# A change to a kernel

A Trainium2 kernel in Tile. Each change is traced through the code before it is run; then its result is given, and at the end why.

## The inputs

From the reference program:

~~~python
D_MODEL = 2048
BATCH = 1
SEQ = 256
DEPTH = 2
GRID_W = 64
HEAD_DIM = 128
N_HEADS = 16
N_KV = 4
GROUP = N_HEADS // N_KV
Q_WIDTH = N_HEADS * HEAD_DIM
KV_WIDTH = N_KV * HEAD_DIM
AXIS_DIM = HEAD_DIM // 2
ROPE_THETA = 10000.0
Q_BLOCK = 128
N_FOURIER_GROUPS = 4
FOURIER_GROUP_DIM = 256
F_WIDTH = N_FOURIER_GROUPS * FOURIER_GROUP_DIM
IN_WIDTH = Q_WIDTH + 2 * KV_WIDTH + F_WIDTH
N_BRANCHES = 2
MEM_TOKENS = 256
X_HEADS = 4
X_HEAD_DIM = 128
X_WIDTH = X_HEADS * X_HEAD_DIM
D_FF = 5632
CONV_WIDTH = 3
EPS = 1e-6
kernel_name = "hybrid_gqa_fourier_memxattn_convffn_encoder"
_drawn_inputs = setup_inputs
def setup_inputs(seed: int = 0) -> dict:
    key = jax.random.key(seed)
    ks = jax.random.split(key, 24)
    L = DEPTH
    def dense(k, shape, fan_in):
        return jax.random.normal(k, shape, jnp.float32) * (fan_in ** -0.5)
    def gain(k, shape):
        return 1.0 + 0.02 * jax.random.normal(k, shape, jnp.float32)
    return {
        'x': jax.random.normal(ks[0], (BATCH, SEQ, D_MODEL), jnp.float32),
        'mem': jax.random.normal(ks[1], (BATCH, MEM_TOKENS, D_MODEL), jnp.float32),
        'mix_pre_g': gain(ks[2], (L, D_MODEL)),
        'w_in': dense(ks[3], (L, D_MODEL, IN_WIDTH), D_MODEL),
        'q_norm_g': gain(ks[4], (L, HEAD_DIM)),
        'k_norm_g': gain(ks[5], (L, HEAD_DIM)),
        'w_attn_o': dense(ks[6], (L, Q_WIDTH, D_MODEL), Q_WIDTH),
        'w_four_o': dense(ks[7], (L, F_WIDTH, D_MODEL), F_WIDTH),
        'w_gate': dense(ks[8], (L, D_MODEL, N_BRANCHES * D_MODEL), D_MODEL),
        'b_gate': 0.01 * jax.random.normal(ks[9], (L, N_BRANCHES * D_MODEL), jnp.float32),
        'w_mix_o': dense(ks[10], (L, D_MODEL, D_MODEL), D_MODEL),
        'mix_post_g': gain(ks[11], (L, D_MODEL)),
        'xa_pre_g': gain(ks[12], (L, D_MODEL)),
        'mem_norm_g': gain(ks[13], (L, D_MODEL)),
        'w_xq': dense(ks[14], (L, D_MODEL, X_WIDTH), D_MODEL),
        'w_xkv': dense(ks[15], (L, D_MODEL, 2 * X_WIDTH), D_MODEL),
        'w_xo': dense(ks[16], (L, X_WIDTH, D_MODEL), X_WIDTH),
        'xa_post_g': gain(ks[17], (L, D_MODEL)),
        'ffn_pre_g': gain(ks[18], (L, D_MODEL)),
        'w_up': dense(ks[19], (L, D_MODEL, 2 * D_FF), D_MODEL),
        'conv_w': dense(ks[20], (L, CONV_WIDTH, 2 * D_FF), CONV_WIDTH),
        'conv_b': 0.01 * jax.random.normal(ks[21], (L, 2 * D_FF), jnp.float32),
        'w_down': dense(ks[22], (L, D_FF, D_MODEL), D_FF),
        'ffn_post_g': gain(ks[23], (L, D_MODEL)),
    }
def setup_inputs(seed=0):
    import zlib
    import numpy as np
    out = dict(_drawn_inputs(seed))
    spreads = {}
    factors = {'q_norm_g': 8.0,
     'k_norm_g': 8.0,
     'b_gate': 8.0,
     'mix_post_g': 2.939,
     'xa_pre_g': 3.614,
     'xa_post_g': 3.38,
     'ffn_pre_g': 2.933,
     'conv_b': 6.088,
     'ffn_post_g': 4.243}
    for name, (base, spread) in spreads.items():
        noise = np.random.default_rng([zlib.crc32(name.encode()), seed]).standard_normal(out[name].shape)
        drawn = base * np.exp(spread * noise) if base else spread * noise
        out[name] = __import__('jax').numpy.asarray(drawn.astype(out[name].dtype))
    for name, factor in factors.items():
        out[name] = (out[name] * factor).astype(out[name].dtype)
    return out
~~~

## The kernel

This version passes the check below. Parts that the changes do not touch are left out, as marked.

~~~python
from contextlib import ExitStack
from itertools import chain
import numpy as np
import concourse.bass as bass
import concourse.tile as tile
from concourse import mybir
from concourse._compat import with_exitstack
F32 = mybir.dt.float32
F32R = mybir.dt.float32r
AF = mybir.ActivationFunctionType
ALU = mybir.AluOpType
AX = mybir.AxisListType
PSUM = bass.MemoryType.PSUM
P = 128
D = 2048
T = 256
L = 2
KT = D // P
# ... lines 19 to 21 left out
DFF = 5632
NQ = 4
QK = DFF // P // NQ
EPS = 1e-6
UW = 2048
HW = 1024
EARLY = 2
O_MIXPRE, O_MIXPOST, O_XAPRE, O_MEMG, O_XAPOST, O_FFNPRE, O_FFNPOST = range(0, 112, 16)
O_BG, O_CW0, O_CW1, O_CW2, O_CB, O_QG, O_KG, NPAR = 112, 144, 232, 320, 408, 496, 497, 498
C_ID, C_COS, C_SIN, NCON = 0, 128, 384, 640
C_T1, C_CC, C_SC, NDFT = 0, 512, 1024, 1536
@with_exitstack
def encoder(ctx: ExitStack, tc: tile.TileContext, t, out):
    nc = tc.nc
    def pool(name, bufs=1, **kw):
        return ctx.enter_context(tc.tile_pool(name=name, bufs=bufs, **kw))
    cp = pool("const")
# ... lines 39 to 45 stand in the diff
    ps_pt = pool("ps_pt", 1, space=PSUM)
    ps_pv = pool("ps_pv", 1, space=PSUM)
    ones = cp.tile([P, P], F32, tag="ones", name="ones")
    nc.vector.memset(ones, 1.0)
    sides = cp.tile([P, 2], F32, tag="sides", name="sides")
    nc.vector.memset(sides, 0.0)
    for a in range(2):
        nc.vector.memset(sides[a * 64 : (a + 1) * 64, a : a + 1], 1.0)
    eps_t = cp.tile([P, 1], F32, tag="eps", name="eps_t")
    nc.vector.memset(eps_t, EPS)
    zero_t = cp.tile([P, 2], F32, tag="zero", name="zero_t")
    nc.vector.memset(zero_t, 0.0)
    con = cp.tile([P, NCON], F32, tag="con", name="con")
    ident = con[:, C_ID : C_ID + P]
    cos_t = con[:, C_COS : C_COS + T]
# ... lines 61 to 69 stand in the diff
        return t2.tile([P, 2, T], dt, tag="t2", name=name)
    def psum(name):
        return ps_mm.tile([P, 512], F32, tag="mm", name=name)
    def psum_pv(name):
        return ps_pv.tile([P, 512], F32, tag="pv", name=name)
# ... lines 75 to 81 stand in the diff
        def __init__(self, src, n=UW, cuts=None):
            self.cuts = cuts or [(c, min(HW, n - c)) for c in range(0, n, HW)]
            self.loaded = [load(src[:, c : c + m], m) for c, m in self.cuts]
            self.parts = []
        def split(self, pieces=2):
            i = len(self.parts)
# ... lines 88 to 94 stand in the diff
            i = max(i for i, (c, _) in enumerate(self.cuts) if c <= col)
            hi, lo = self.parts[i]
            c = col - self.cuts[i][0]
            return hi[:, c : c + width], lo[:, c : c + width]
    def unit(src, n=UW):
        w = Unit(src, n)
        w.split()
        return w
    def block(ps, w, col, a, first, last):
        hi, lo = w(col)
        nc.tensor.matmul(ps, hi, a, start=first, stop=False, skip_group_check=True)
        nc.tensor.matmul(ps[:, :T], lo, a[:, 0:T], start=False, stop=last, skip_group_check=True)
    def block_merged(ps, w, col, a, first, last):
        hi, lo = w(col)
        for i, (x, y) in enumerate(((hi, a[:, :T]), (hi, a[:, T:]), (lo, a[:, :T]))):
            nc.tensor.matmul(ps[:, :T], x, y, start=first and i == 0, stop=last and i == 2)
    def flat(a, kt):
        return a[:, kt].rearrange("p s n -> p (s n)")
    def ws_chunk(src, A, nkt, name="ws", blk=block, between=None):
        w = unit(src, nkt * P)
        ps = psum(name)
        for k in range(nkt):
            blk(ps, w, k * P, flat(A, k), k == 0, k == nkt - 1)
            if k == 8 and between is not None:
                between()
        return ps
    def ko_ws(src, A, dst):
        w = Unit(src[0])
        w.split(1)
        yield
        w.split()
        yield
        pss = [psum(f"ko{j}") for j in range(4)]
        for g in range(4):
            ahead = unit(src[g + 1]) if g < 3 else None
            yield
            for k in range(4):
                kt = 4 * g + k
                for j in range(4):
                    block_merged(pss[j], w, k * 512 + j * P, flat(A, kt), kt == 0, kt == KT - 1)
            w = ahead
            if g == 3:
                for j in range(4):
                    nc.scalar.copy(dst[j], pss[j][:, :T])
            yield
    def ko_as(src, A, pss, w0=None):
# ... lines 141 to 146 left out
        for g in range(4):
            ahead = unit(src[g + 1]) if g < 3 else None
            yield
            for k in range(4):
                kt = 4 * g + k
                hi, lo = w(k * 512, 512)
                for j in range(2):
                    ah = A[:, kt, 0, j * P : (j + 1) * P]
                    al = A[:, kt, 1, j * P : (j + 1) * P]
# ... lines 156 to 160 left out
    def run(gen):
        for _ in gen:
            pass
    def merge(ps, dst):
        b = tmp1("half")
        nc.scalar.copy(b, ps[:, T : 2 * T])
        nc.vector.tensor_add(dst, ps[:, :T], b)
    def split(src, dst):
        nc.scalar.copy(dst[:, 0], src)
        nc.vector.tensor_sub(dst[:, 1], src, dst[:, 0].bitcast(F32))
    def scaled_split(src, gain, dst):
        hi, lo = dst if isinstance(dst, list) else (dst[:, 0], dst[:, 1])
        nc.scalar.activation(hi, src, AF.Copy, scale=gain)
        return nc.vector.scalar_tensor_tensor(
            out=lo, in0=src, scalar=gain, in1=hi.bitcast(F32), op0=ALU.mult, op1=ALU.subtract
# ... lines 176 to 182 stand in the diff
            self.waiting = []
        def add(self, src):
            pair = len(src.shape) == 3
            if self.n < 2 and not (self.n and pair):
                sq = self.acc if pair else self.acc[:, self.n]
            else:
                sq = tmp2("sq") if pair else tmp1("sq1")
            nc.scalar.activation(sq, src, AF.Square)
            if 1 < self.n < self.ahead:
                acc = self.acc if pair else self.acc[:, self.n % 2]
                nc.gpsimd.tensor_add(acc, acc, sq)
            self.n += 2 if pair else 1
            if self.n == self.ahead:
                nc.gpsimd.tensor_add(self.acc[:, 0], self.acc[:, 0], self.acc[:, 1])
                self.waiting.append((self.acc[:, 0], self.n))
            elif self.n > self.ahead:
                self.waiting += [(sq[:, 0], 1), (sq[:, 1], 1)] if pair else [(sq, 1)]
        def flush(self):
            if self.seen == 0 and self.waiting:
                nc.tensor.matmul(self.ps[:, 0:2], ones, zero_t, start=True, stop=False, skip_group_check=True)
            for a, n in self.waiting:
                self.seen += n
                for j in range(2):
                    nc.tensor.matmul(
                        self.ps[:, j : j + 1],
                        a[:, j * P : (j + 1) * P],
                        ones[:, 0:1],
                        start=False,
                        stop=self.seen == KT,
                        skip_group_check=True,
                    )
            self.waiting = []
    def rstd(ps):
        s = sm.tile([P, 2], F32, tag="std_t", name="std_t")
        root = nc.scalar.activation(s, ps[:, 0:2], AF.Sqrt, scale=1.0 / D, bias=eps_t)
        r = sm.tile([P, 2], F32, tag="rstd_t", name="rstd_t")
        nc.vector.reciprocal(r, s)
        return r, root
    def spread(r, ps):
        n = r.shape[1]
        for j in range(n):
            dg = sm.tile([P, P], F32, tag="dg", name="dg", bufs=2)
            i = nc.vector.tensor_scalar_mul(dg, ident, r[:, j : j + 1])
            nc.tensor.matmul(ps[:, j * P : (j + 1) * P], ones, dg, start=True, stop=True, skip_group_check=True)
        return i
    def rsqrt(v, name):
        shape = list(v.shape)
        r = sm.tile(shape, F32, tag=f"{name}_r", name="r", bufs=1)
        nc.scalar.activation(r, v, AF.Sqrt)
        nc.vector.reciprocal(r, r)
        a = sm.tile(shape, F32, tag=f"{name}_a", name="a", bufs=1)
        nc.vector.scalar_tensor_tensor(out=a, in0=v, scalar=-0.5, in1=r, op0=ALU.mult, op1=ALU.mult)
        nc.vector.tensor_mul(a, a, r)
        nc.vector.scalar_tensor_tensor(out=r, in0=a, scalar=1.5, in1=r, op0=ALU.add, op1=ALU.mult)
        return r
    def sqrt_ahead(src):
# ... lines 239 to 301 stand in the diff
            passes = [(q[0], k[0]), (q[0], k[1]), (q[1], k[0])] if isinstance(q, list) else [(q, k)]
            for i, (a, b) in enumerate(passes):
                nc.tensor.matmul(sc[:, j], a[:, j * P : (j + 1) * P], b, start=i == 0, stop=i == len(passes) - 1)
        mx = sm.tile([P, 2], F32, tag="mx", name="mx")
        nc.vector.tensor_reduce(mx, sc, axis=AX.X, op=ALU.max)
        nb = sm.tile([P, 2], F32, tag="nb", name="nb")
        nc.vector.scalar_tensor_tensor(out=nb, in0=mx, scalar=-1.0, in1=qs, op0=ALU.mult, op1=ALU.mult)
        e = tmp2("e")
        su = sm.tile([P, 2], F32, tag="su", name="su")
        for j in range(2):
            nc.scalar.activation(
                e[:, j], sc[:, j], AF.Exp, scale=qs[:, j : j + 1], bias=nb[:, j : j + 1], accum_out=su[:, j : j + 1]
# ... lines 314 to 319 left out
    def att_out(h, e, v, o):
        pt = psum_pt("pt").rearrange("p (k n) -> p k n", k=2)
# ... lines 322 to 325 left out
        et = [tmp2("et", F32R), tmp2("et_lo", F32R)] if parted else [tmp2("et")]
# ... lines 327 to 339 left out
    def gains_of(p_, g0):
        return [p_[:, g0 + k : g0 + k + 1] for k in range(KT)]
    class Rows:
        def __init__(self, name):
            self.tiles = [big.tile([P, 8, 2, T], F32R, tag=tag, name=name) for tag in ("C", "D")]
        def __getitem__(self, key):
            return self.tiles[key[1] // 8][(key[0], key[1] % 8) + key[2:]]
    def operand(name):
        return big.tile([P, KT, 2, T], F32R, tag="A", name=name)
    sqrt_ahead(eps_t)
    par = pars[0]
    nc.sync.dma_start(par[:, :O_MIXPOST], t["par"][0][:, :O_MIXPOST])
    load_x(0, 2)
    w0 = Unit(t["w_vu"][0, 0, 0], cuts=[(0, 512), (512, 512), (1024, HW)])
    load_x(2, 2)
    nc.sync.dma_start(par[:, O_MIXPOST:], t["par"][0][:, O_MIXPOST:])
    A = operand("A_mix")
    pss_v = []
    feed = ko_as(t["w_vu"][0, 0], A, pss_v, w0)
    gains = gains_of(par, O_MIXPRE)
    sums = Sums("acc_x", psum_pt("ps_pre"), KT)
# ... lines 361 to 375 stand in the diff
    for l in range(L):
        kv = big.tile([P, 2, 8, T], F32R, tag="C", name="kv")
        k_hl = kv[:, 0].rearrange("p (k s) n -> p k s n", s=2)
        v_hl = [kv[:, 1, c : c + 4].rearrange("p (k a) n -> p k (a n)", k=2) for c in (0, 4)]
        kug = big.tile([P, 16, T], F32, tag="D", name="kug")
        k_r, early_gates = kug[:, 0:4], kug[:, 12 : 12 + 2 * EARLY]
        u_s = kug[:, 4:12].rearrange("p (k a) n -> p k (a n)", k=2)
        O = big.tile([P, NH, 2, T], F32R, tag="B", name="O")
        hb = sm.tile([P, 2 * KT], F32, tag="hb", name="hb", bufs=1)
        nc.vector.tensor_scalar_mul(hb, par[:, O_BG : O_BG + 2 * KT], 0.5)
        def token_major(pss, dst):
            for j in range(2):
                nc.scalar.activation(dst[:, j], pss[j], AF.Copy, scale=pre.t[:, j : j + 1])
        pss = []
# ... lines 390 to 396 stand in the diff
        token_major(pss, u_s[:, :, 0:512])
        pss = []
        run(ko_as(t["w_vu"][l, 2], A, pss))
        pre.everywhere()
        token_major(pss, u_s[:, :, 512:1024])
        def rope(raw, g, dst):
            x2 = tmp2("x2")
            for a, b in ((0, 32), (32, 0), (64, 96), (96, 64)):
                nc.scalar.activation(x2[a : a + 32], raw[b : b + 32], AF.Copy, scale=par[b : b + 32, g : g + 1])
            nc.vector.scalar_tensor_tensor(
                out=dst, in0=raw, scalar=par[:, g : g + 1], in1=cos_t[:, None, :].to_broadcast([P, 2, T]),
# ... lines 408 to 411 left out
        def heads(w, i, n, g, dst):
            raw = tmp2("raw")
# ... lines 414 to 417 left out
            sq = tmp2("hsq")
# ... lines 419 to 422 left out
            if dst is None:
                dst = tmp2("q")
# ... lines 425 to 445 left out
        before = None
        for j, n, g, dst, w0 in pairs:
# ... lines 448 to 455 left out
            if n is qs and j in (2, 4):
# ... lines 457 to 459 left out
                kk = k_r[:, i : i + 2]
# ... lines 461 to 466 left out
        F = big.tile([P, 8, 2, T], F32R, tag="F", name="F")
        def tokens(g):
            ab = tmp2("ab")
            ps = psum("dft1")
            for c in range(2):
                for k in range(2):
                    nc.tensor.matmul(
                        ps[:, c * T : (c + 1) * T],
                        u_s[:, k, (2 * g + c) * P : (2 * g + c + 1) * P],
                        dft_s[:, k],
                        start=k == 0,
                        stop=k == 1,
                    )
            nc.scalar.copy(ab.rearrange("p a n -> p (a n)"), ps)
            return ab
# ... lines 482 to 536 left out
        before = None
        for h in range(NH + 1):
# ... lines 539 to 547 left out
            parts = [lambda kt, j=j, p=p: p[:, kt, j * P : (j + 1) * P] for p in v_hl]
            before = att_out(h, e, parts, O) if h < NH else None
        run(early)
        def merged(c):
            a = tmp1("ao")
            merge(ws_chunk(t["w_ao"][l, c], O, KT, name="a"), a)
            nc.vector.scalar_tensor_tensor(out=a, in0=gates[c][0], scalar=1.0, in1=a, op0=ALU.add, op1=ALU.mult)
            nc.vector.tensor_add(a, a, gates[c][1])
            return a
        M = Rows("M")
        for c in range(KT):
# ... lines 559 to 600 stand in the diff
        def memory(c, MA, p_, msum=None):
            if c % 2 == 0:
                m = tmp2("m")
                nc.sync.dma_start(m, t["mem"][:, c * T : (c + 2) * T].rearrange("p (k n) -> p k n", k=2))
                held[:] = [m]
# ... lines 606 to 612 stand in the diff
            r, _ = rstd(ps)
            rm_t = cp.tile([P, 2], F32, tag="rm_t", name="rm_t")
            nc.vector.tensor_copy(rm_t, r)
            spread(rm_t, ps[:, T:])
            rm_b = mk[:, 0]
            nc.scalar.copy(rm_b, ps[:, T:])
        xb = big.tile([P, 12, T], F32, tag="D", name="xb")
        qx, kx = xb[:, 0:4], xb[:, 4:8]
        vx = xb[:, 8:12].rearrange("p (k a) n -> p k (a n)", k=2)
        def memory_key(src, MA, dst):
            w = unit(src)
            yield
            ps = psum_pt("kx")
            for k in range(KT):
                block(ps, w, k * P, flat(MA, k), k == 0, k == KT - 1)
# ... lines 628 to 641 stand in the diff
        pss = []
# ... lines 643 to 657 stand in the diff
            nc.scalar.activation(
                r, u, AF.Identity, scale=par[:, O_CW1 + c : O_CW1 + c + 1], bias=par[:, O_CB + c : O_CB + c + 1]
            )
            nc.vector.scalar_tensor_tensor(
                out=r[:, 1:T], in0=u[:, 0 : T - 1], scalar=par[:, O_CW0 + c : O_CW0 + c + 1], in1=r[:, 1:T],
                op0=ALU.mult, op1=ALU.add,
            )
            nc.vector.scalar_tensor_tensor(
                out=r[:, 0 : T - 1], in0=u[:, 1:T], scalar=par[:, O_CW2 + c : O_CW2 + c + 1], in1=r[:, 0 : T - 1],
                op0=ALU.mult, op1=ALU.add,
# ... lines 668 to 670 left out
        G = [None] * NQ
        def up(c):
            qt, i = divmod(c, QK)
            if i == 0:
                G[qt] = Rows("G") if qt % 2 == 0 else big.tile([P, QK, 2, T], F32R, tag="B", name="G")
# ... lines 676 to 682 stand in the diff
                    merge(ps, u)
                r.append(conv(u, b * NC + c, "cv"))
# ... lines 685 to 694 stand in the diff
        y = None
        for qt in range(NQ):
            until = min(NC, (qt + 1) * QK + (AHEAD if qt + 1 < NQ else 0))
            for c in range(done, until):
# ... lines 699 to 744 stand in the diff
    v = v.transpose(2, 1, 0, 3)
    if order is not None:
        v = v[order]
    return np.ascontiguousarray(v).reshape(v.shape[0], P, nk * P)
def _packed(w, nk, per):
    u = _units(w, None, 0, nk)
    return np.ascontiguousarray(u.reshape(-1, per, P, nk * P).transpose(0, 2, 1, 3)).reshape(-1, P, per * nk * P)
def _outer(w):
    k, n = w.shape
    v = w.reshape(4, 4, P, n // 512, 512).transpose(3, 0, 2, 1, 4)
    return np.ascontiguousarray(v).reshape(n // 512, 4, P, 2048)
def _cols(v):
# ... lines 757 to 762 stand in the diff
    c[:, C_ID : C_ID + P] = np.eye(P, dtype=np.float32)
    inv = (1.0 / (np.float32(10000.0) ** (np.arange(0, 64, 2, dtype=np.float32) / np.float32(64)))).astype(np.float32)
    tok = np.arange(T)
    pos = np.stack([tok // 64, tok % 64]).astype(np.float32)
    for half in range(2):
        ang = (inv[:, None] * pos[half][None, :]).astype(np.float32).astype(np.float64)
        for part in range(2):
            p0 = half * 64 + part * 32
            c[p0 : p0 + 32, C_COS : C_COS + T] = np.cos(ang)
            c[p0 : p0 + 32, C_SIN : C_SIN + T] = np.sin(ang) * (-1.0 if part == 0 else 1.0)
    n = np.arange(T)
    ang = 2.0 * np.pi * ((n[:, None] * n[None, :]) % T) / T
    s = np.concatenate([np.cos(ang)[:, :129], np.sin(ang)[:, 1:128]], axis=1)
    for col, m in ((C_T1, s), (C_CC, np.cos(ang) / T), (C_SC, np.sin(ang) / T)):
        d[:, col : col + 2 * T] = m.reshape(2, P, T).transpose(1, 0, 2).reshape(P, 2 * T)
# ... lines 778 to 784 stand in the diff
    pairs = [b * NC + c for c in range(NC) for b in range(2)]
    for l in range(L):
        for o, n in (
            (O_MIXPRE, "mix_pre_g"), (O_MIXPOST, "mix_post_g"), (O_XAPRE, "xa_pre_g"), (O_MEMG, "mem_norm_g"),
            (O_XAPOST, "xa_post_g"), (O_FFNPRE, "ffn_pre_g"), (O_FFNPOST, "ffn_post_g"), (O_BG, "b_gate"),
            (O_CB, "conv_b"), (O_QG, "q_norm_g"), (O_KG, "k_norm_g"),
        ):
            v = _cols(i[n][l])
            par[l, :, o : o + v.shape[1]] = v
        for j, o in enumerate((O_CW0, O_CW1, O_CW2)):
            par[l, :, o : o + 2 * NC] = _cols(i["conv_w"][l, j])
        w = i["w_in"][l]
        st["w_vu"].append(_outer(w[:, 2560:]))
        st["w_qk"].append(_units(w[:, :2560], list(range(16, 20)) + list(range(16)), 0, KT))
# ... lines 799 to 814 stand in the diff
    return a
def kernel(**inputs):
    import concourse.bacc as bacc
    from concourse.bass_utils import run_bass_kernel_spmd
    arrays = _layout({k: np.asarray(v) for k, v in inputs.items()})
    nc = bacc.Bacc("TRN2", target_bir_lowering=False, num_devices=1)
    t = {
# ... lines 822 to 830 stand in the diff
~~~

## The check

Each version is built for the chip and then run in the instruction-level simulator with its race detector on. The run must end, and the outputs must be finite and agree with the reference within bounds. A version can fail by a data race, a semaphore race, a deadlock, NaN or inf, wrong values, a read of memory that it has not written, or a refusal by the build. The simulator fills memory that was never written with NaN and refuses most reads of bytes that still belong to an earlier tile. Tile gives a tile its slot at its first write; tiles of one tag take their slots in the order in which the code first writes them, while other ready work may be reordered; a deadlock over slots is found when the kernel is built. The race detector takes semaphore waits and drains, with what follows from them, as order. Queue order serves between TensorE's matmuls and transposes, except in the row-tile case below; on another engine it does not order a compute instruction's write after an earlier compute instruction's read, whatever the distance. It also counts as data races, when nothing orders them, two engines on one PSUM bank and 32-partition quadrant, reads included; two matmuls from different row tiles of one tiling mode into one bank and quadrant; and two Pool instructions in which different Q7 cores both read or both write the same 16 partitions, the cores being counted from each operand's start partition. A wait on an engine's compute instruction covers its earlier compute instructions. Most reads of SBUF or PSUM bytes last written under another tensor's name are refused, padding included.

## Change 1, to the kernel above

~~~diff
--- before.py
+++ after.py
@@ -39,7 +39,8 @@
     big = pool("big")
     wp = pool("weights", 2)
     t1 = pool("tmp1", 5)
-    t2 = pool("tmp2", 5)
+    t2 = pool("tmp2", 4)
+    gp = pool("gains", 2)
     sm = pool("small", 4)
     ps_mm = pool("ps_mm", 4, space=PSUM)
     ps_sc = pool("ps_sc", 2, space=PSUM)
@@ -61,9 +62,10 @@
     sin_t = con[:, C_SIN : C_SIN + T]
     mk = cp.tile([P, 2, T], F32, tag="mk", name="mk")
     pars = [cp.tile([P, NPAR], F32, tag=f"par{l}", name=f"par{l}") for l in range(L)]
-    X = big.tile([P, KT, T], F32, tag="X", name="X")
+    X = big.tile([P, 2, D], F32, tag="X", name="X")
+    xf = big.tile([P, KT, T], F32, tag="F", name="xf")
     def load_x(k, n):
-        nc.sync.dma_start(X[:, k : k + n], t["x"][:, k * T : (k + n) * T].rearrange("p (k n) -> p k n", k=n))
+        nc.sync.dma_start(xf[:, k : k + n], t["x"][:, k * T : (k + n) * T].rearrange("p (k n) -> p k n", k=n))
     def tmp1(name, dt=F32):
         return t1.tile([P, T], dt, tag="t1", name=name)
     def tmp2(name, dt=F32):
@@ -75,7 +77,7 @@
     def psum_pt(name):
         return ps_pt.tile([P, 512], F32, tag="pt", name=name)
     def load(src, n=HW):
-        w = wp.tile([P, HW], F32, tag="w32", name="w32", bufs=5)
+        w = wp.tile([P, HW], F32, tag="w32", name="w32", bufs=4)
         nc.sync.dma_start(w[:, :n], src)
         return w
     class Unit:
@@ -88,7 +90,7 @@
             for (_, m), w in list(zip(self.cuts, self.loaded))[i : i + pieces]:
                 hi = wp.tile([P, HW], F32R, tag="whi", name="whi", bufs=4)
                 nc.scalar.copy(hi[:, :m], w[:, :m])
-                lo = wp.tile([P, HW], F32R, tag="wlo", name="wlo", bufs=3)
+                lo = wp.tile([P, HW], F32R, tag="wlo", name="wlo", bufs=4)
                 nc.vector.tensor_sub(lo[:, :m], w[:, :m], hi[:, :m].bitcast(F32))
                 self.parts.append((hi, lo))
         def __call__(self, col, width=P):
@@ -176,7 +178,7 @@
         )
     class Sums:
         def __init__(self, name, ps, ahead, acc=None):
-            self.acc = acc if acc is not None else sm.tile([P, 2, T], F32, tag="acc", name=name, bufs=1)
+            self.acc = acc if acc is not None else big.tile([P, 2, T], F32, tag="D", name=name)
             self.ps = ps
             self.ahead = ahead
             self.n = self.seen = 0
@@ -239,63 +241,146 @@
         j = sm.tile([P, 1], F32, tag="junk", name="junk")
         nc.scalar.activation(j, src, AF.Sqrt)
     class Pre:
-        def __init__(self, sums):
-            self.sums = sums
-        def tokens(self, eps=False):
-            self.sums.flush()
-            self.t, _ = rstd(self.sums.ps)
-            if eps:
-                self.et = sm.tile([P, 2], F32, tag="et", name="et", bufs=2)
-                nc.vector.tensor_scalar(
-                    self.et, self.sums.ps[:, 0:2], EPS / D, EPS * EPS, op0=ALU.mult, op1=ALU.add
-                )
+        def of_sums(self, sums):
+            sums.flush()
+            self.ps = sums.ps
+            self.t, _ = rstd(sums.ps)
+            self.eps(sums.ps[:, 0:2])
+        def of_squares(self, ss):
+            tot = sm.tile([P, 2], F32, tag="tot", name="tot")
+            nc.vector.reduce_sum(tot, ss, axis=AX.X)
+            self.t, _ = rstd(tot)
+            self.eps(tot)
+            self.ps = psum_pt("ps_pre")
+        def eps(self, tot):
+            self.et = sm.tile([P, 2], F32, tag="et", name="et", bufs=2)
+            nc.vector.tensor_scalar(self.et, tot, EPS / D, EPS * EPS, op0=ALU.mult, op1=ALU.add)
         def everywhere(self):
-            ps = self.sums.ps
-            spread(self.t, ps[:, T:])
+            spread(self.t, self.ps[:, T:])
             self.b = sm.tile([P, T], F32, tag="rb", name="rb", bufs=1)
-            nc.scalar.copy(self.b, ps[:, T:])
-    def post_pre(y, ysum, gains, A, feed, fill=None):
+            nc.scalar.copy(self.b, self.ps[:, T:])
+    def squares(src, dst):
+        nc.scalar.activation(tmp2("sq").rearrange("p a n -> p (a n)"), src, AF.Square, accum_out=dst)
+    def mm_rows(ps, S, k, j, w, col, first, last):
+        hi, lo = w(col, 512)
+        s = S[:, k]
+        ah, al = s[:, 0, j * P : (j + 1) * P], s[:, 1, j * P : (j + 1) * P]
+        nc.tensor.matmul(ps, ah, hi, start=first, stop=False)
+        nc.tensor.matmul(ps, ah, lo, start=False, stop=False)
+        nc.tensor.matmul(ps, al, hi, start=False, stop=last)
+    class Columns:
+        def __init__(self, src, A):
+            self.src, self.A, self.w = src, A, [None] * 4
+            self.ps = None
+        def prepare(self, g):
+            self.w[g] = unit(self.src[g])
+        def block(self, g, j):
+            if self.ps is None:
+                self.ps = [psum(f"as{i}") for i in range(2)]
+            for i in range(4):
+                k = 4 * g + i
+                mm_rows(self.ps[j], self.A, k, j, self.w[g], i * 512, k == 0, k == KT - 1)
+    class Out:
+        def __init__(self, row):
+            self.row = row
+            self.y = big.tile([P, 2, D], F32, tag="F", name="y")
+            self.ss = sm.tile([P, 2, 4], F32, tag="ss", name="ss")
+            self.r = [None, None]
+            self.g = {}
+        def gain(self, n):
+            g = gp.tile([P, 512], F32, tag="gb", name="gb")
+            nc.sync.dma_start(g, self.row[n * 512 : (n + 1) * 512].partition_broadcast(P))
+            self.g[n] = g
+        def at(self, j, n):
+            return self.y[:, j, n * 512 : (n + 1) * 512]
+        def take(self, j, n, ps, add):
+            src = ps
+            if add:
+                src = self.at(j, n)
+                nc.vector.tensor_add(src, src, ps)
+            squares(src, self.ss[:, j, n : n + 1])
+            nc.vector.tensor_mul(self.at(j, n), src, self.g[n])
+        def partial(self, j):
+            b = sm.tile([P, 1], F32, tag=f"part{j}", name="part", bufs=1)
+            nc.vector.reduce_sum(b, self.ss[:, j, 0:3], axis=AX.X)
+            nc.vector.tensor_scalar(b, b, 1.0 / D, EPS, op0=ALU.mult, op1=ALU.add)
+            return b
+        def factor(self, j, b):
+            s = sm.tile([P, 1], F32, tag="std1", name="std1")
+            nc.scalar.activation(s, self.ss[:, j, 3:4], AF.Sqrt, scale=1.0 / D, bias=b)
+            self.r[j] = sm.tile([P, 1], F32, tag="rstd1", name="rstd1")
+            nc.vector.reciprocal(self.r[j], s)
+    def products(src, S, nk, begin, finish, last, before_last):
+        late = []
+        for n in range(4):
+            begin(n)
+            pss = [psum(f"y{j}") for j in range(2)]
+            split_at = nk
+            if isinstance(last, tuple):
+                split_at = 0 if n >= last[0] else nk
+            elif n == 3:
+                split_at = last
+            for k0 in range(0, nk, 4):
+                m = min(4, nk - k0)
+                w = unit(src[n][:, k0 * 512 : (k0 + m) * 512], m * 512)
+                if n == 3 and k0 + m >= nk:
+                    before_last()
+                for k in range(k0, k0 + m):
+                    if k >= split_at:
+                        late.append((n, pss, k, w, (k - k0) * 512))
+                        continue
+                    for j in range(2):
+                        mm_rows(pss[j], S, k, j, w, (k - k0) * 512, k == 0, k == nk - 1)
+            if split_at == nk:
+                for j in range(2):
+                    finish(j, n, pss[j])
+            yield n
+        for j in range(2):
+            for n, pss, k, w, col in late:
+                mm_rows(pss[j], S, k, j, w, col, k == 0, k == nk - 1)
+                if k == nk - 1:
+                    finish(j, n, pss[j])
+            yield 4 + j
+    def renew(y, j, n, gains, A, ss):
+        x = X[:, j, n * 512 : (n + 1) * 512]
+        nc.vector.scalar_tensor_tensor(out=x, in0=y.at(j, n), scalar=y.r[j], in1=x, op0=ALU.mult, op1=ALU.add)
+        if A is None:
+            nc.sync.dma_start(out[:, j, n * 512 : (n + 1) * 512], x)
+            return
+        pt = ps_sc.tile([P, 4, P], F32, tag="sc", name="xt")
+        for i in range(4):
+            nc.tensor.transpose(pt[:, i], x[:, i * P : (i + 1) * P], ident)
+        for i in range(4):
+            k = 4 * n + i
+            scaled_split(pt[:, i], gains[k], [A[:, k, p, j * P : (j + 1) * P] for p in range(2)])
+        squares(x, ss[:, j, n : n + 1])
+    def boundary(y, steps, gains, A, cols, fill=None):
+        ss = None if A is None else sm.tile([P, 2, 4], F32, tag="ss_pre", name="ss_pre")
+        parts = [y.partial(j) for j in range(2)]
+        next(steps)
+        y.factor(0, parts[0])
+        next(steps)
         if fill is not None:
-            next(fill)
-        if feed is not None:
-            next(feed)
-        ysum.flush()
-        ps = ysum.ps
-        rt, root = rstd(ps)
-        diag = spread(rt, ps[:, T:])
-        if fill is not None:
-            next(fill)
+            run(fill)
+        for n in range(2):
+            renew(y, 0, n, gains, A, ss)
         if A is not None:
-            sums = Sums("acc_pre", psum_pt("ps_pre"), KT)
-        R = ps[:, T:]
-        for k in range(0, KT, 2):
-            for i in range(2 if k == 0 and A is not None else 1):
-                kk = slice(i, i + 1) if k == 0 and A is not None else slice(k, k + 2)
-                m = kk.stop - kk.start
-                d = tmp2("dx")
-                nc.vector.tensor_mul(d[:, :m], y[:, kk], R[:, None, :].to_broadcast([P, m, T]))
-                on_pool = k > 0 if A is not None else k % 8 != 2 and k != 14
-                (nc.gpsimd if on_pool else nc.vector).tensor_add(X[:, kk], X[:, kk], d[:, :m])
-                if k == 0 and i == 0:
-                    R = tmp1("rb_post")
-                    nc.scalar.copy(R, ps[:, T:])
+            for n in range(2):
+                cols.block(n, 0)
+        y.factor(1, parts[1])
+        for n in range(2):
+            renew(y, 1, n, gains, A, ss)
+        if A is not None:
+            for n in range(2):
+                cols.block(n, 1)
+            for n in range(2, 4):
+                cols.prepare(n)
+        for j in range(2):
+            for n in range(2, 4):
+                renew(y, j, n, gains, A, ss)
                 if A is not None:
-                    for c in range(kk.start, kk.stop):
-                        lo = scaled_split(X[:, c], gains[c], A[:, c])
-                        if c == 0 or c % 4 == 1 or c % 4 == 3:
-                            with tc.issue_after(lo.ins):
-                                next(feed)
-            if A is not None:
-                if k >= 4:
-                    sums.add(X[:, k - 4 : k - 2])
-                if k == 6 and fill is not None:
-                    run(fill)
-            else:
-                nc.sync.dma_start(out[:, k * T : (k + 2) * T].rearrange("p (k n) -> p k n", k=2), X[:, k : k + 2])
-        if A is not None:
-            for k in (KT - 4, KT - 2):
-                sums.add(X[:, k : k + 2])
-        return None if A is None else Pre(sums)
+                    cols.block(n, j)
+        return ss
     def att_scores(q, k, qs):
         sc = ps_sc.tile([P, 2, T], F32, tag="sc", name="sc")
         for j in range(2):
@@ -361,15 +446,16 @@
     for k in range(KT):
         if k % 4 == 0 and k < 12:
             load_x(k + 4, 4)
-        scaled_split(X[:, k], gains[k], A[:, k])
+        scaled_split(xf[:, k], gains[k], A[:, k])
         if k == 1:
             next(feed)
             next(feed)
         if k % 2:
-            sums.add(X[:, k - 1 : k + 1])
+            sums.add(xf[:, k - 1 : k + 1])
             next(feed)
     nc.sync.dma_start(con, t["con"])
-    pre = Pre(sums)
+    nc.sync.dma_start(X, t["xt"])
+    pre = Pre()
     for l in range(1, L):
         nc.sync.dma_start(pars[l], t["par"][l])
     rm_b = rm_t = None
@@ -390,7 +476,10 @@
         feed = ko_as(t["w_vu"][l, 1], A, pss)
         for _ in range(4):
             next(feed)
-        pre.tokens(True)
+        if l == 0:
+            pre.of_sums(sums)
+        else:
+            pre.of_squares(ss)
         for j in range(2):
             scaled_split(pss_v[j], pre.t[:, j : j + 1], [v[:, j] for v in v_hl])
         run(feed)
@@ -559,42 +648,6 @@
             if c >= EARLY:
                 run(chain(gated(c, 0), gated(c, 1), fourier(c)))
             scaled_split(merged(c), 0.5, M[:, c])
-        def projected(src, A_in, nkt, per, g_post, between=None):
-            y = big.tile([P, KT, T], F32, tag="F", name="y")
-            ysum = Sums("acc_y", psum_pv("ps_post"), KT - 2)
-            gains = gains_of(par, g_post)
-            raw = None
-            for c0 in range(0, KT, per):
-                w = unit(src[c0 // per], per * nkt * P)
-                for i in range(per):
-                    c = c0 + i
-                    ps = psum("y")
-                    whole = per > 1 or c == KT - 1
-                    for k in range(nkt):
-                        (block_merged if whole else block)(
-                            ps, w, (i * nkt + k) * P, flat(A_in, k), k == 0, k == nkt - 1
-                        )
-                        if c == KT - 1 and k == 8:
-                            ysum.flush()
-                    if whole:
-                        ysum.add(ps[:, :T])
-                        nc.vector.tensor_scalar_mul(y[:, c], ps[:, :T], gains[c])
-                    else:
-                        if raw is None:
-                            raw = tmp2("yraw")
-                        r = raw[:, c % 2]
-                        merge(ps, r)
-                        nc.scalar.activation(y[:, c], r, AF.Copy, scale=gains[c])
-                        if c == KT - 2:
-                            ysum.add(r)
-                        elif c % 2:
-                            ysum.add(raw)
-                            raw = None
-                    if c == 1:
-                        sqrt_ahead(ysum.acc[:, 0, 0:1])
-                    if between is not None:
-                        between(c)
-            return y, ysum
         MA = big.tile([P, KT, 2, T], F32R, tag="B", name="MA")
         msum = Sums("acc_m", psum_pt("ps_m"), KT, mk) if l == 0 else None
         held = []
@@ -606,7 +659,20 @@
                 if msum is not None:
                     msum.add(m)
             scaled_split(held[0][:, c % 2], p_[:, O_MEMG + c : O_MEMG + c + 1], MA[:, c])
-        y, ysum = projected(t["w_mo"][l], M, KT, 1, O_MIXPOST, lambda c: memory(c, MA, par, msum))
+        y = Out(t["gpost"][l, 0])
+        A = operand("A_xa")
+        cols = Columns(t["w_xq"][l], A)
+        def taken(j, n, ps):
+            y.take(j, n, ps, False)
+        def ahead():
+            sqrt_ahead(y.ss[:, 0, 0:1])
+            for g in range(2):
+                cols.prepare(g)
+        steps = products(t["w_mo"][l], M, KT, y.gain, taken, 12, ahead)
+        for n in range(4):
+            next(steps)
+            for c in range(4 * n, 4 * n + 4):
+                memory(c, MA, par, msum)
         if l == 0:
             ps = msum.ps
             msum.flush()
@@ -628,14 +694,22 @@
             yield
             merge(ps, dst)
             nc.vector.tensor_mul(dst, dst, rm_b)
-        A = operand("A_xa")
-        feed = ko_ws(t["w_xq"][l], A, [qx[:, j] for j in range(4)])
-        pre = post_pre(y, ysum, gains_of(par, O_XAPRE), A, feed, memory_key(t["w_xk"][l, 1 if l else 0], MA, kx[:, 1 if l else 0]))
+        ss = boundary(y, steps, gains_of(par, O_XAPRE), A, cols, memory_key(t["w_xk"][l, 1 if l else 0], MA, kx[:, 1 if l else 0]))
+        qt = tmp2("qt"), tmp2("qt")
+        qt = [q.rearrange("p a n -> p (a n)") for q in qt]
+        for j in range(2):
+            nc.scalar.copy(qt[j], cols.ps[j])
         for j in range(2 if l else 1, 4):
             run(memory_key(t["w_xk"][l, j], MA, kx[:, j]))
         if l:
             nc.scalar.copy(kx[:, 0], kx_next)
-        pre.tokens()
+        for j in range(2):
+            pt = ps_sc.tile([P, 4, P], F32, tag="sc", name="qxt")
+            for h in range(4):
+                nc.tensor.transpose(pt[:, h], qt[j][:, h * P : (h + 1) * P], ident)
+            nc.scalar.copy(qx[:, :, j * P : (j + 1) * P], pt)
+        pre = Pre()
+        pre.of_squares(ss)
         qsx = sm.tile([P, 2], F32, tag="qsx", name="qsx")
         nc.vector.tensor_scalar_mul(qsx, pre.t, float(P) ** -0.5)
         ex = [att_scores(qx[:, h], kx[:, h], qsx) for h in range(4)]
@@ -643,15 +717,20 @@
         run(ko_as(t["w_xv"][l], MA, pss))
         for j in range(2):
             nc.scalar.activation(vx[:, j], pss[j], AF.Copy, scale=rm_t[:, j : j + 1])
-        OX = big.tile([P, 4, 2, T], F32R, tag="A", name="OX")
+        OX = big.tile([P, 4, 2, T], F32R, tag="C", name="OX")
         for h in range(4):
             run(att_out(h, ex[h], lambda kt, h=h: vx[:, kt, h * P : (h + 1) * P], OX))
-        y, ysum = projected(t["w_xo"][l], OX, 4, 4, O_XAPOST)
+        y = Out(t["gpost"][l, 1])
         A = operand("A_ff")
-        first = [tmp2("up0"), tmp2("up1")]
-        first = [first[j // 2][:, j % 2] for j in range(4)]
-        feed = ko_ws(t["w_up_ko"][l], A, first)
-        pre = post_pre(y, ysum, gains_of(par, O_FFNPRE), A, feed)
+        cols = Columns(t["w_up_ko"][l], A)
+        steps = products(t["w_xo"][l], OX, 4, y.gain, taken, (2,), ahead)
+        for n in range(4):
+            next(steps)
+        ss = boundary(y, steps, gains_of(par, O_FFNPRE), A, cols)
+        ut = tmp2("ut"), tmp2("ut")
+        ut = [u.rearrange("p a n -> p (a n)") for u in ut]
+        for j in range(2):
+            nc.scalar.copy(ut[j], cols.ps[j])
         def conv(u, c, name):
             nc.vector.tensor_mul(u, u, pre.b)
             r = tmp1(name)
@@ -676,7 +755,8 @@
             r = []
             for b in range(2):
                 if c < 2:
-                    u = first[2 * c + b]
+                    u = tmp1("u")
+                    nc.scalar.copy(u, firsts[c][:, b])
                 else:
                     u = tmp1("u")
                     ps = third[b] if c == 2 else ws_chunk(t["w_up"][l, 2 * (c - 2) + b], A, KT, name="up")
@@ -685,10 +765,17 @@
             nc.scalar.activation(r[0], r[0], AF.Gelu_apprx_tanh)
             nc.vector.tensor_mul(r[0], r[0], r[1])
             split(r[0], G[qt][:, i])
+        pre = Pre()
+        pre.of_squares(ss)
         third = [ws_chunk(t["w_up"][l, 0], A, KT, name="up")]
-        pre.tokens()
+        firsts = [ps_sc.tile([P, 2, T], F32, tag="sc", name="ut") for _ in range(2)]
+        for i in range(4):
+            for j in range(2):
+                nc.tensor.transpose(
+                    firsts[i // 2][:, i % 2, j * P : (j + 1) * P], ut[j][:, i * P : (i + 1) * P], ident
+                )
+        pre.everywhere()
         third.append(ws_chunk(t["w_up"][l, 1], A, KT, name="up"))
-        pre.everywhere()
         MA_next = None
         AHEAD = 1
         done = 0
@@ -699,46 +786,41 @@
                 up(c)
             done = until
             if qt == 0:
-                y = big.tile([P, KT, T], F32, tag="F", name="yf")
-            if qt == NQ - 1:
-                ysum = Sums("acc_f", psum_pv("ps_post"), KT - 2)
-                gains = gains_of(par, O_FFNPOST)
-            for c in range(KT):
-                last = qt == NQ - 1 and c == KT - 1
-                ps = ws_chunk(
-                    t["w_dn"][l, qt, c], G[qt], QK, "dn", block_merged if last else block, ysum.flush if last else None
-                )
+                y = Out(t["gpost"][l, 2])
+            more = qt == NQ - 1 and l + 1 < L
+            def first_or_more(j, n, ps, qt=qt):
                 if qt == 0:
-                    merge(ps, y[:, c])
-                elif last:
-                    nc.vector.tensor_add(y[:, c], y[:, c], ps[:, :T])
+                    nc.scalar.copy(y.at(j, n), ps)
+                elif qt < NQ - 1:
+                    nc.vector.tensor_add(y.at(j, n), y.at(j, n), ps)
                 else:
-                    nc.vector.tensor_add(y[:, c], y[:, c], ps[:, :T])
-                    nc.vector.tensor_add(y[:, c], y[:, c], ps[:, T:])
-                if qt == NQ - 1:
-                    if l + 1 < L:
-                        if c == 0:
-                            MA_next = Rows("MA_next")
+                    y.take(j, n, ps, True)
+            if more:
+                A = operand("A_mix")
+                cols = Columns(t["w_vu"][l + 1, 0], A)
+            def before_last(qt=qt, more=more):
+                if more:
+                    ahead()
+                elif qt == NQ - 1:
+                    sqrt_ahead(y.ss[:, 0, 0:1])
+            steps = products(t["w_dn"][l, qt], G[qt], QK, y.gain if qt == NQ - 1 else lambda n: None, first_or_more, 8 if qt == NQ - 1 else QK, before_last)
+            for n in range(4):
+                next(steps)
+                if more:
+                    if n == 0:
+                        MA_next = Rows("MA_next")
+                    for c in range(4 * n, 4 * n + 4):
                         memory(c, MA_next, pars[l + 1])
-                    if c == 3:
-                        sqrt_ahead(ysum.acc[:, 0, 0:1])
-                    if c >= KT - 2:
-                        ysum.add(y[:, c])
-                        nc.scalar.activation(y[:, c], y[:, c], AF.Copy, scale=gains[c])
-                    elif c % 2:
-                        ysum.add(y[:, c - 1 : c + 1])
-                        for i in (c - 1, c):
-                            nc.scalar.activation(y[:, i], y[:, i], AF.Copy, scale=gains[i])
+            if qt < NQ - 1:
+                run(steps)
         if l + 1 < L:
-            A = operand("A_mix")
-            pss_v = []
-            feed = ko_as(t["w_vu"][l + 1, 0], A, pss_v)
             kx_next = mk[:, 1]
             fill = memory_key(t["w_xk"][l + 1, 0], MA_next, kx_next)
-            pre = post_pre(y, ysum, gains_of(pars[l + 1], O_MIXPRE), A, feed, fill)
             par = pars[l + 1]
+            ss = boundary(y, steps, gains_of(par, O_MIXPRE), A, cols, fill)
+            pss_v = cols.ps
         else:
-            post_pre(y, ysum, None, None, None)
+            boundary(y, steps, None, None, None)
 def _units(w, order, k0, nk):
     k, n = w.shape
     v = w.reshape(k // P, P, n // P, P)[k0 : k0 + nk]
@@ -757,6 +839,12 @@
     return np.ascontiguousarray(v.reshape(-1, P).T)
 def _fm(x):
     return np.ascontiguousarray(x.T.reshape(KT, P, T).transpose(1, 0, 2)).reshape(P, KT * T)
+def _tm(x):
+    return np.ascontiguousarray(x.reshape(2, P, D).transpose(1, 0, 2))
+def _rows(w):
+    k, n = w.shape
+    v = w.reshape(k // P, P, n // 512, 512).transpose(2, 1, 0, 3)
+    return np.ascontiguousarray(v).reshape(n // 512, P, k // P * 512)
 def _constants():
     c = np.zeros((P, NCON), np.float32)
     d = np.zeros((P, NDFT), np.float32)
@@ -778,7 +866,8 @@
     return c, d
 def _layout(i):
     NC = DFF // P
-    a = {"x": _fm(i["x"][0]), "mem": _fm(i["mem"][0])}
+    a = {"x": _fm(i["x"][0]), "mem": _fm(i["mem"][0]), "xt": _tm(i["x"][0])}
+    a["gpost"] = np.stack([i[n] for n in ("mix_post_g", "xa_post_g", "ffn_post_g")], axis=1)
     a["con"], a["dft"] = _constants()
     par = np.zeros((L, P, NPAR), np.float32)
     st = {k: [] for k in ("w_vu", "w_qk", "w_g", "w_fo", "w_ao", "w_mo", "w_xk", "w_xv", "w_xq", "w_xo", "w_up_ko", "w_up", "w_dn")}
@@ -799,16 +888,16 @@
         st["w_g"].append(_units(i["w_gate"][l], [b * KT + c for c in range(KT) for b in range(2)], 0, KT))
         st["w_fo"].append(_packed(i["w_four_o"][l], 8, 2))
         st["w_ao"].append(_units(i["w_attn_o"][l], None, 0, KT))
-        st["w_mo"].append(_units(i["w_mix_o"][l], None, 0, KT))
+        st["w_mo"].append(_rows(i["w_mix_o"][l]))
         st["w_xk"].append(_units(i["w_xkv"][l][:, :512], None, 0, KT))
         st["w_xv"].append(_outer(i["w_xkv"][l][:, 512:])[0])
         st["w_xq"].append(_outer(i["w_xq"][l])[0])
-        st["w_xo"].append(_packed(i["w_xo"][l], 4, 4))
+        st["w_xo"].append(_rows(i["w_xo"][l]))
         w = i["w_up"][l]
         first = np.concatenate([w[:, c * P : (c + 1) * P] for c in pairs[:4]], axis=1)
         st["w_up_ko"].append(_outer(first)[0])
         st["w_up"].append(_units(w, pairs[4:], 0, KT))
-        st["w_dn"].append(np.stack([_units(i["w_down"][l], None, q * QK, QK) for q in range(NQ)]))
+        st["w_dn"].append(np.stack([_rows(i["w_down"][l][q * QK * P : (q + 1) * QK * P]) for q in range(NQ)]))
     a["par"] = par
     for k, v in st.items():
         a[k] = np.stack(v)
@@ -822,9 +911,9 @@
         k: nc.dram_tensor(f"in_{k}", v.shape, mybir.dt.from_np(v.dtype), kind="ExternalInput").ap()
         for k, v in arrays.items()
     }
-    out = nc.dram_tensor("out", (P, KT * T), F32, kind="ExternalOutput").ap()
+    out = nc.dram_tensor("out", (P, 2, D), F32, kind="ExternalOutput").ap()
     with tile.TileContext(nc) as tc:
         encoder(tc, t, out)
     r = run_bass_kernel_spmd(nc, [{f"in_{k}": v for k, v in arrays.items()}], core_ids=[0])
     got = r.results[0]["out"]
-    return np.ascontiguousarray(got.reshape(P, KT, T).transpose(1, 0, 2).reshape(D, T).T).reshape(1, T, D)
+    return np.ascontiguousarray(got.reshape(P, 2, D).transpose(1, 0, 2)).reshape(1, T, D)
~~~

### Trace

1. The hunks, in order.
 - Pools: `t2` 5 to 4, new `gp` (2), `w32` 5 to 4, `wlo` 3 to 4.
 - `X` becomes token-major `[P, 2, D]`; `xf` in tag F takes the old x load; `Sums.acc` moves to tag D.
 - `Pre` gains `of_sums` and `of_squares`. New: `squares`, `mm_rows`, `Columns`, `Out`, `products`, `renew`, `boundary`.
 - The prologue reads `xf`, then loads `X` from `t["xt"]`.
 - `projected` is removed; the mix, cross-attention and down projections use `products` with `last` equal to 12, `(2,)` and 8 or QK.
 - `OX` moves from tag A to C. `cols.ps` is transposed through `ps_sc` into `qx` and `firsts`.
 - The host layouts gain `_tm`, `_rows`, `gpost`; the output is `(P, 2, D)`.

2. Space. `t2` loses 2 KiB, `w32` 4 KiB, `acc` 2 KiB; `wlo` adds 4 KiB and `gp` two tiles of 2 KiB. 4 + 4 - 8 is zero, plus a few hundred bytes of `ss`, `ss_pre`, `tot`, `std1`, `rstd1`, `part`. `X` and `xf` are 16 KiB each, as the tiles before them in X and F. Growth is small.

3. Tag D at the start: does `acc_x` collide with `kug`? `acc_x` is read by `sums.flush()` inside `pre.of_sums(sums)`, and `kug` is first written by `token_major(pss, u_s[:, :, 0:512])`, later in the code. The order closes it. `xf` is read only in the prologue, before `F` is written.

4. Tags C and D around the mix boundary. M's D half is read by the late products of `w_mo` (n = 3, k = 12 to 15). `xb` takes D with `kx` in `memory_key`, whose `run(fill)` follows both `next(steps)` in `boundary`. All M reads come first. `OX` in C comes later still, and `G[0]` in C and D after `w_xo` is exhausted. Tag A passes from A_xa to A_ff with no `OX` between.

5. PSUM slots. In `w_xo` with `last=(2,)`, n = 0 and n = 1 finish at once; n = 2 and 3 are late. The first writes in `mm` are n0 y0, y1, n1 y0, y1, then n2 y0, n3 y0, n2 y1, n3 y1: four slots, each freed by an earlier `finish`. The `as0` and `as1` blocks come after both late passes. Different engines reading one bank (`squares` on ScalarE, `tensor_mul` on VectorE) are kept apart by the framework's bank tracking.

6. Weight slots. At n = 3 of `w_xo`, units n2 and n3 hold four `whi` and four `wlo`. `ahead()` then prepares two more units, four further tiles each. Can the matmuls releasing n2 be stuck behind that? Late j = 0 and j = 1 matmuls need only n2, n3 and PSUM slots already free, not the new units, so the release can come. The gain tiles g[2] and g[3] fit two `gp` buffers, since g[0] and g[1] are used up by the finished n = 0 and 1.

7. `t2` with four slots. `qt` holds two until the transposes; `ut` likewise. `ex` holds four `e` tiles, and `att_out` writes `et` after transposing `e` into `pt`; its inner lines are left out, as are those of the head loop. No printed line shows a fifth tile that must coexist.

8. `Out.ss` is `[P, 2, 4]`, one column per n, with no memset. Its only writer is `squares(src, self.ss[:, j, n : n + 1])` in `take`, called by `finish`. Its readers are `partial`, `self.ss[:, j, 0:3]`, `factor`, column 3, and `sqrt_ahead`, column 0. Is every column written before it is read?
 - Mix: `last` = 12, an integer, so `split_at` is 16 for n = 0 to 2 and `finish` runs there. At `parts = [y.partial(j) for j in range(2)]` columns 0, 1, 2 are present. The first `next(steps)` runs late j = 0 and writes column 3, j = 0; then `factor(0, ...)`. This closes.
 - Down, qt = 3: `last` = 8, the same shape. This closes.
 - Cross: `last=(2,)`, so `split_at = 0 if n >= last[0] else nk`. n = 0 and 1 give 4 and finish. n = 2 gives 0: every k satisfies `k >= split_at`, all four products go to `late`, and `if split_at == nk` is false, so no `finish(j, 2, ...)`. n = 3 is the same.

9. Following the cross case. The caller does four `next(steps)`, leaving the generator at `yield 3`. `boundary` then begins with `parts = [y.partial(j) for j in range(2)]`, before its first `next(steps)`. `partial(0)` issues `nc.vector.reduce_sum(b, self.ss[:, j, 0:3], axis=AX.X)`: columns 0 and 1 are written, column 2 is not. Column 2 for j = 0 is written only in the first `next(steps)` after it, for j = 1 in the second. The framework orders what is traced: this read has no earlier writer of column 2, and the later write becomes a write after read, so no schedule puts the write first.

10. What lies in those bytes? Tag `ss` is in `sm`, four buffers. Layer 0's mix `Out` is the first tile and the cross `Out` the second, so a slot nothing wrote before. The bytes of column 2 are never-written memory, filled with NaN by the simulator. The sum, `b`, the `Sqrt` bias and `y.r` would all be NaN, and `renew` would spread it into X and A_ff. The read itself is the first event.

11. The rest, briefly. `of_squares` reads `ss_pre` after `renew` has written all eight columns. `ps_pre` is written by `spread` in its upper 256 columns before the copy. `_rows` gives k-major 512-column blocks, matching `i * 512` in `mm_rows`; `_tm` matches `X` and the output reshape. `firsts` and `qx` receive all blocks before reading. The `transpose` calls write fp32 from fp32 into PSUM, which the Trainium skill's PSUM page allows as input-dtype output.

12. Weighing. Slots, tags, banks and layouts close on the printed lines. One fault holds on every schedule: in the cross-attention boundary of layer 0, `partial` sums column 2 of `ss` before any instruction has written it. The NaN that follows is a consequence of that read. The forecast is a read of memory that was never written.

Verdict before the run: it reads memory that it has not written, or goes out of bounds (chance of passing: 4 in 100).

### Result

The version read memory that it had not written, or went out of bounds.

~~~text
RuntimeError: Attempt to read data for sbuf tensor ss_7007 (id: 1158) accessed memory that's partially uninitialized
~~~

## Trying a fix

Steps 8 to 10 found this fault: `ss_7007` is the cross-attention `Out.ss`, partially uninitialized because column 2 is still empty when `partial` sums `self.ss[:, j, 0:3]`. The repair must put each token half's `partial` after the `next(steps)` that finishes that half.

~~~diff
--- before.py
+++ after.py
@@ -357,7 +357,6 @@
     def boundary(y, steps, gains, A, cols, fill=None):
         ss = None if A is None else sm.tile([P, 2, 4], F32, tag="ss_pre", name="ss_pre")
-        parts = [y.partial(j) for j in range(2)]
         next(steps)
-        y.factor(0, parts[0])
+        y.factor(0, y.partial(0))
         next(steps)
         if fill is not None:
@@ -368,5 +367,5 @@
             for n in range(2):
                 cols.block(n, 0)
-        y.factor(1, parts[1])
+        y.factor(1, y.partial(1))
         for n in range(2):
             renew(y, 1, n, gains, A, ss)
~~~

After the first `next(steps)`, columns 0 to 3 of half 0 are written for every value of `last`; after the second, those of half 1. Both `partial` calls now follow their writers, so Tile orders the reads. No tile, slot or byte is added, and `part0` and `part1` keep one buffer each. The remaining risk is a later race or value error that the stopped run never reached; the layouts and the sum of squares check out on the printed lines. Chance of passing: 80 in 100.

The patched version passed the check.

The run confirms that the read ahead of its writer was the fault and that no other one stopped this version; the patched version was not run on a chip. The patch cures it. It gives up the early place of `partial` in the code for the mix and down calls too, where columns 0 to 2 were already written. `y.partial(1)` could also stand right after the second `next(steps)`, before `fill`. Neither hunk was tested alone.

## Why change 1 failed

A read traced ahead of its writer gets no edge from it and takes what the slot held; the rule comes from the code and the message. Before the change, `projected` had added all its sums or queued them before `post_pre` called `ysum.flush()`, so no reduction ran ahead of a deferred column. On a chip (not run) the order of change 1 would put stale bytes in place of column 2 into the root-mean-square factor, so the values would be wrong there too.

The trace in hindsight. Step 11 reaches the right conclusion about the layout but names the wrong line: `i * 512` stands in `Columns.block`, whose weights come from `_outer`, while the `_rows` weights are read at `(k - k0) * 512` in `products`, which does match. Steps 8, 9 and 10 decided the case and hold: the first runs `last` through `products` for each caller, the second places the read before the first `next(steps)`, the third names the state of the slot. The message confirms the tile's name and the kind of read. Step 7 partly rested on left-out lines, in `att_out` and the head loop. The patched version, which differs only in `boundary`, settles that the slot counts, tag moves and space of steps 2 to 7 pass the check.

To carry over. When a generator defers the last iterations of a loop and a partial reduction is taken between its steps, list for every caller's argument which columns are written at that point, and compare them with the slice reduced.
